# A change to a kernel

A Trainium2 kernel in raw Bass. Each change is traced through the code before it is run; then its result is given, and at the end why.

## The inputs

From the reference program:

~~~python
D_MODEL = 1024
BATCH = 1
SEQ = 512
DEPTH = 1
HEAD_DIM = 64
NSA_HEADS = 8
NSA_KV_GROUPS = 2
NSA_HPG = NSA_HEADS // NSA_KV_GROUPS
CMP_BLOCK = 32
CMP_STRIDE = 16
CMP_HIDDEN = 256
SEL_BLOCK = 64
SEL_TOPK = 16
NSA_WINDOW = 512
Q_BLOCK = 128
FORCE_SCORE = 1e6
DIL_GROUPS = ((128, 1), (512, 4), (2048, 16))
DIL_HPG = 4
DIL_HEADS = DIL_HPG * len(DIL_GROUPS)
DIL_BLOCK = 128
D_FF = -(-8 * D_MODEL // (3 * 256)) * 256
NSA_Q = NSA_HEADS * HEAD_DIM
NSA_KV = 3 * 2 * NSA_KV_GROUPS * HEAD_DIM
NSA_GATE = NSA_HEADS * 3
DIL_QKV = 3 * DIL_HEADS * HEAD_DIM
MERGE_GATE = 2 * D_MODEL
IN_SPLITS = tuple(int(c) for c in np.cumsum([NSA_Q, NSA_KV, NSA_GATE, DIL_QKV]))
D_IN = NSA_Q + NSA_KV + NSA_GATE + DIL_QKV + MERGE_GATE
NSA_OUT = NSA_HEADS * HEAD_DIM
DIL_OUT = DIL_HPG * HEAD_DIM
N_ALIBI = NSA_HEADS + DIL_HEADS
EPS = 1e-6
NEG_INF = -1e30
TINY = 1e-30
kernel_name = "hybrid_nsa_dilated_alibi_trunk"
_drawn_inputs = setup_inputs
def setup_inputs(seed: int = 0) -> dict:
    key = jax.random.key(seed)
    ks = jax.random.split(key, 16)
    def nrm(k, shape, fan):
        return jax.random.normal(k, shape, jnp.float32) * (fan ** -0.5)
    def gain(k, shape):
        return 1.0 + 0.01 * jax.random.normal(k, shape, jnp.float32)
    return {
        "x": jax.random.normal(ks[0], (BATCH, SEQ, D_MODEL), jnp.float32),
        "norm_mix": gain(ks[1], (DEPTH, D_MODEL)),
        "w_in": nrm(ks[2], (DEPTH, D_MODEL, D_IN), D_MODEL),
        "pe_k": 0.1 * jax.random.normal(ks[3], (DEPTH, CMP_BLOCK, HEAD_DIM), jnp.float32),
        "pe_v": 0.1 * jax.random.normal(ks[4], (DEPTH, CMP_BLOCK, HEAD_DIM), jnp.float32),
        "w_ck1": nrm(ks[5], (DEPTH, CMP_BLOCK * HEAD_DIM, CMP_HIDDEN), CMP_BLOCK * HEAD_DIM),
        "w_ck2": nrm(ks[6], (DEPTH, CMP_HIDDEN, HEAD_DIM), CMP_HIDDEN),
        "w_cv1": nrm(ks[7], (DEPTH, CMP_BLOCK * HEAD_DIM, CMP_HIDDEN), CMP_BLOCK * HEAD_DIM),
        "w_cv2": nrm(ks[8], (DEPTH, CMP_HIDDEN, HEAD_DIM), CMP_HIDDEN),
        "w_up_nsa": nrm(ks[9], (DEPTH, NSA_OUT, D_MODEL), NSA_OUT),
        "w_up_dil": nrm(ks[10], (DEPTH, DIL_OUT, D_MODEL), DIL_OUT),
        "w_out": nrm(ks[11], (DEPTH, D_MODEL, D_MODEL), D_MODEL),
        "norm_ffn": gain(ks[12], (DEPTH, D_MODEL)),
        "w_ffn_in": nrm(ks[13], (DEPTH, D_MODEL, 2 * D_FF), D_MODEL),
        "w_ffn_out": nrm(ks[14], (DEPTH, D_FF, D_MODEL), D_FF),
        "norm_final": gain(ks[15], (D_MODEL,)),
    }
def setup_inputs(seed=0):
    import zlib
    import numpy as np
    out = dict(_drawn_inputs(seed))
    spreads = {}
    factors = {'norm_mix': 8.0, 'pe_k': 8.0, 'pe_v': 10.514, 'norm_ffn': 33.077, 'norm_final': 32.717}
    for name, (base, spread) in spreads.items():
        noise = np.random.default_rng([zlib.crc32(name.encode()), seed]).standard_normal(out[name].shape)
        drawn = base * np.exp(spread * noise) if base else spread * noise
        out[name] = __import__('jax').numpy.asarray(drawn.astype(out[name].dtype))
    for name, factor in factors.items():
        out[name] = (out[name] * factor).astype(out[name].dtype)
    return out
~~~

## The kernel

This version passes the check below. Parts that the changes do not touch are left out, as marked.

~~~python
from contextlib import ExitStack
import concourse.bass as bass
from concourse import mybir
F32 = mybir.dt.float32
F32R = mybir.dt.float32r
I32 = mybir.dt.int32
ALU = mybir.AluOpType
ACT = mybir.ActivationFunctionType
AX = mybir.AxisListType
P = 128
D = 1024
S = 512
KC = D // P
TT = S // P
HD = 64
NH = 8
NG = 3
# ... lines 18 to 26 stand in the diff
PARTS_ORDER = (0, 2, 1, 6, 3, 7, 4, 8, 5, 9, 10)
SUMS_ORDER = (2, 3, 4, 5, 6, 7)
BY_POOL = 2
A_BESIDE = {0: (("sums", 2),), 1: (("parts", 6),), 2: (("parts", 3), ("sums", 3)), 3: (("parts", 7),),
            4: (("parts", 4), ("sums", 4)), 5: (("parts", 8),), 6: (("parts", 5), ("sums", 5)), 7: (("parts", 9),),
# ... lines 32 to 42 left out
QSCALE = HD ** -0.5
# ... lines 44 to 48 left out
VA_N = 280
U_CMP, U_QB, U_KB, U_VB, U_QA, U_KA, U_VA, U_GM, U_UP, U_WO, U_IN = 0, 1, 4, 7, 10, 12, 13, 14, 22, 26, 30
SLOT = KC * VA_N
TILES = [(u, a) for u in range(U_UP) for a in range(4 if u in (7, 8, 9, 13) else 2)]
FIRST_TILE = {u: TILES.index((u, 0)) for u in range(U_UP)}
# ... lines 54 to 69 left out
def schedule():
# ... lines 71 to 106 left out
    halves = []
# ... lines 108 to 117 left out
    halves = [(n, 4 * h) for n in tile for h in range(2)]
# ... lines 119 to 173 left out
def trunk(nc, x, norm_mix, w_in, pe_k, pe_v, w_ck1, w_ck2, w_cv1, w_cv2, w_up_nsa, w_up_dil,
          w_out, norm_ffn, w_ffn_in, w_ffn_out, norm_final, out, scratch):
    with ExitStack() as ctx:
        def sem(name):
            return ctx.enter_context(nc.semaphore(name))
        def at(name, shape, offset, dt=F32):
            return nc.alloc_sbuf_tensor_at(name, [P, *shape], dt, offset=offset)
        A = BASE
# ... lines 182 to 184 left out
        C = B + 6 * 4 * SLOT
        Dd = C + 16384
        G = Dd + 36864
        H = G + 4 * 4400
# ... lines 189 to 232 left out
        cvec = at("cvec", [48], G + 15360)
# ... lines 234 to 243 left out
        rrow = at("rrow", [S], H + 12288)
# ... lines 245 to 253 left out
        hhi, hlo = (at(f"h_{k}", [KC, S], Dd + o, F32R) for k, o in (("hi", 0), ("lo", 16384)))
# ... lines 255 to 283 left out
        gs = at("gate_scaled", [2, S], H + 4096)
# ... lines 285 to 292 left out
        thi = at("t_hi", [4, 4, 256], C, F32R)
        tlo = at("t_lo", [4, 4, 256], A + 45056, F32R)
        t7 = at("t_sums", [4, 4, 256], A + 45056)
# ... lines 296 to 299 left out
        ps = [twin[i // 2][:, i % 2, :] for i in range(8)]
# ... lines 301 to 307 left out
        hi_done, lo_done, w_used = sem("hi_done"), sem("lo_done"), sem("w_used")
# ... lines 309 to 314 left out
        r_ready, r_spread, rrow_ready, ones_ready = (
            sem(k) for k in ("r_ready", "r_spread", "rrow_ready", "ones_ready"))
# ... lines 317 to 331 left out
            sem(k) for k in ("cs_ready", "cs_added", "cs_sub", "cs_exp", "cp_ready", "ct_ready", "pct_ready"))
        cbias_ready, vc_zeroed, vc_ready = (sem(k) for k in ("cbias_ready", "vc_zeroed", "vc_ready"))
        gate_tanh, gate_ready = sem("gate_tanh"), sem("gate_ready")
        s_ready, s_max, s_exp, p_ready, t_ready, t_evac, o_ready, y_evac = (
# ... lines 336 to 342 stand in the diff
        ab_ready, m_sum, m_hi, m_lo = (sem(k) for k in ("ab_ready", "m_sum", "m_hi", "m_lo"))
        wo_ready, x2_sum, x2_ss, h_turned, h_hi, h_lo = (
            sem(k) for k in ("wo_ready", "x2_sum", "x2_ss", "h_turned", "h_hi", "h_lo"))
        gu_ready, g_scaled, gu_tanh, gt_mul, gu_free = (
            sem(k) for k in ("gu_ready", "g_scaled", "gu_tanh", "gt_mul", "gu_free"))
# ... lines 348 to 357 left out
        def split_part(u):
            first = 16 if u == U_IN else 0
            return slice(first, first + unit_parts(u)[1])
        def unit_used(u):
# ... lines 362 to 367 left out
            if u < U_IN - 1:
# ... lines 369 to 372 left out
        def a_sums_of(eng, p, done, count):
            dst = a_added[p]
            eng.wait_ge(gu_free, 2 * p + 4)
            eng.tensor_tensor(dst[:, 0], a_quarter(p, 1, 0), a_quarter(p, 1, 1), ALU.add).then_inc(done, 1)
            eng.tensor_tensor(dst[:, 1], a_quarter(p, 1, 0), a_quarter(p, 0, 0), ALU.subtract).then_inc(done, 1)
            eng.wait_ge(done, count + 2)
            eng.tensor_tensor(dst[:, 2], dst[:, 1], a_quarter(p, 1, 1), ALU.add).then_inc(done, 1)
            eng.wait_ge(done, count + 3)
            eng.tensor_tensor(dst[:, 3], a_quarter(p, 0, 1), dst[:, 2], ALU.subtract).then_inc(done, 1)
# ... lines 382 to 409 left out
        def _(sp_):
            w_in_v = w_in[0].rearrange("(k p) n -> p k n", p=P)
            def load(u):
                if u >= 2:
                    sp_.wait_ge(lo_done, u - 1)
                full = raw_full[u % 2]
                if u < U_UP:
                    dst = slot_view(raw, u, KC, VA_N if u == U_VA else 256)
# ... lines 418 to 424 left out
                    else:
                        c = C_KC if u == U_CMP else C_QB + 256 * (u - U_QB) if u < U_QA else C_GM + 256 * (u - U_GM)
                        for k in (0, 4):
                            sp_.dma_start(dst[:, k:k + 4, :], w_in_v[:, k:k + 4, c:c + 256]).then_inc(full, 16)
                        return
                    for a, b, c in cuts:
                        sp_.dma_start(dst[:, :, a:b], w_in_v[:, :, c:c + b - a]).then_inc(full, 16)
                elif u < U_WO:
                    cols = slice(256 * (u - U_UP), 256 * (u - U_UP) + 256)
                    dst = slot_view(raw, u, 6, 256)
                    for t in range(2):
                        src = w_up_nsa[0, 256 * t:256 * t + 256, cols].rearrange("(j d) n -> d j n", d=HD)
                        sp_.dma_start(dst[HD * t:HD * t + HD, 0:4, :], src).then_inc(full, 16)
                    src = w_up_dil[0, :, cols].rearrange("(t p) n -> p t n", p=P)
                    sp_.dma_start(dst[:, 4:6, :], src).then_inc(full, 16)
                else:
                    dst = slot_view(raw, u, 2, D)
                    for k in range(2):
                        r = 256 * (u - U_WO) + P * k
                        sp_.dma_start(dst[:, k, :], w_out[0, r:r + P, :]).then_inc(full, 16)
# ... lines 445 to 498 left out
            def load_in(s, j, count):
                sp_.wait_ge(lo_done, count)
                dst = slot_view(raw, s, KC, 256)
# ... lines 502 to 508 left out
            sp_.dma_start(x2_rows, x2[:]).then_inc(x2_out, 16)
# ... lines 510 to 512 left out
            def load_out(n):
                if n < 2:
                    sp_.wait_ge(lo_done, U_IN + FT - 1 + n)
# ... lines 516 to 521 left out
            for n in range(OUT_N):
                load_out(n)
                if n == 12:
                    sp_.wait_ge(x2_out, 16)
# ... lines 526 to 540 left out
        def _(pool):
            steps = [0]
            def link(ins):
                steps[0] += 1
                ins.then_inc(pool_step, 1)
                pool.wait_ge(pool_step, steps[0])
# ... lines 547 to 559 left out
            pool.wait_ge(n_turned, KC)
# ... lines 561 to 574 left out
            for r in range(4):
                rows = slice(CMP * r, CMP * r + CMP)
                pool.tensor_copy(vcst[rows, r, :, :], vc[rows, :, :]).then_inc(vc_ready, 1)
            for f in range(KC):
# ... lines 579 to 602 stand in the diff
                    pool.wait_ge(*multiplied(u - 2))
                pool.tensor_tensor(s7[s][:, 0], w[:, 0:4, P:256], w[:, 4:8, P:256], ALU.add).then_inc(s_sums, 1)
                pool.wait_ge(s_sums, 4 * k + 1)
                pool.tensor_tensor(s7[s][:, 1], s7[s][:, 0], w[:, 0:4, 0:P], ALU.subtract).then_inc(s_sums, 1)
                if u - 2 in SEVEN:
                    pool.wait_ge(m_done, 7 * sevens(u - 2) + 6)
                pool.tensor_tensor(s7[s][:, 2], w[:, 0:4, 0:P], w[:, 0:4, P:256], ALU.subtract).then_inc(s_sums, 1)
                pool.wait_ge(*multiplied(u - 2))
                pool.wait_ge(s_sums, 4 * k + 2)
                pool.tensor_tensor(s7[s][:, 3], w[:, 4:8, 0:P], s7[s][:, 1], ALU.subtract).then_inc(s_sums, 1)
            pool.wait_ge(m_done, 7 * sevens(FT - 2) + 7)
            a_sums_of(pool, 2, s_sums, 4 * N7)
            pool.wait_ge(m_done, 7 * len(SEVEN) - 1)
            a_sums_of(pool, 3, s_sums, 4 * N7 + 4)
            pool.memset(zeros[1].bitcast(F32), 0.0).then_inc(zeros_ready, 1)
            pool.wait_ge(parts_lo, PARTS_ORDER.index(8) + 1)
            pool.memset(zeros[0].bitcast(F32), 0.0).then_inc(zeros_ready, 1)
        @block.scalar
        def _(act):
# ... lines 622 to 632 left out
            def first_split_hi(q):
                part = slice(512 * q, 512 * q + 512)
                act.wait_ge(first_raw[q], 16)
                act.copy(whi[0][:, part], raw[0][:, part]).then_inc(hi_done if q == 3 else first_hi, 1)
            def second_split_hi(h):
                part = slice(1024 * h, 1024 * h + 1024)
# ... lines 639 to 647 left out
            def turned_hi(k):
                act.wait_ge(n_turned, k + 1)
                act.activation(nhi[:, k, :], ps[k % 4][:], ACT.Copy, scale=cvec[:, k:k + 1]).then_inc(n_hi, 1)
# ... lines 651 to 670 left out
            def tile(n):
# ... lines 672 to 679 left out
                elif by_act(n):
# ... lines 681 to 683 left out
                    if u == U_VA:
                        act.activation(gate[:, a, :], b[:, 256:VA_N], ACT.Tanh, scale=rhalf[:, 0, a:a + 1]).then_inc(gate_tanh, 1)
                        if a == 0:
                            act.wait_ge(v_rows_out[1], 16)
                    dst = va[:, a, :] if u == U_VA else vb[:, 0, a, :] if u == U_VB else vnat[u - U_VB - 1][:, a, :]
                    act.activation(dst, b[:, 0:256], ACT.Copy, scale=st[:, 3, a:a + 1]).then_inc(tile_evac_act, 1)
            def gate_of_merge(n):
                act.wait_ge(tile_evac_dve, evac_count(n))
                f = 2 * (TILES[n][0] - U_GM) + TILES[n][1]
                act.activation(gm[:, f, :], gm[:, f, :], ACT.Tanh, scale=0.5).then_inc(gm_tanh, 1)
            def cmp_hidden():
                act.wait_ge(h_ready, 1)
                act.activation(th[:], ps[2][:, 0:CH], ACT.Tanh, scale=0.5).then_inc(h_tanh, 1)
# ... lines 697 to 786 left out
            for f in range(KC):
# ... lines 788 to 791 left out
            for u in range(U_WO + 1, U_IN + 1):
                split_hi(u)
            def square_x2(t):
                act.wait_ge(x2_sum, 2 * t + 2)
# ... lines 796 to 801 stand in the diff
                    for k in range(4 * half, 4 * half + 4):
# ... lines 803 to 810 stand in the diff
                if u >= 2:
                    act.wait_ge(*multiplied(u - 2))
                else:
                    act.wait_ge(gu_ready, 1)
                act.copy(whi[s][:, 0:2048], raw[s][:, 0:2048]).then_inc(hi_done, 1)
            def plain_hi(u):
                s = u % 2
                act.wait_ge(raw_full[s], raw_count(U_IN + u))
                same = [v for v in SEVEN if v < u and v % 2 == s]
                if same:
                    act.wait_ge(m_done, 7 * sevens(same[-1]) + 3)
                w = slot_view(raw, s, KC, 256)
                act.copy(ahi7[s][0][:], w[:, :, 0:P]).then_inc(wa_hi, 1)
                act.copy(ahi7[s][1][:], w[:, 4:8, P:256]).then_inc(wa_hi, 1)
            def sums_hi(u, half):
# ... lines 826 to 829 left out
                pair = slice(2 * half, 2 * half + 2)
# ... lines 831 to 835 left out
                    act.wait_ge(u2_made, k)
                    act.wait_ge(g_sums, k)
                act.copy(m1u4u3[:, 0, :], ps[4 * (u % 2) + 1][:, 0:256]).then_inc(m1_out, 1)
            def tanh_gate(u):
# ... lines 840 to 866 stand in the diff
                    if u + 1 in SEVEN:
                        plain_hi(u + 1)
                        sums_hi(u + 1, 0)
                        sums_hi(u + 1, 1)
                elif u + 1 in SEVEN:
                    plain_hi(u + 1)
                    tanh_gate(u - 1)
                    sums_hi(u + 1, 0)
                    sums_hi(u + 1, 1)
                else:
                    tanh_gate(u - 1)
                    unit_hi(u + 1)
            def w_parts_hi(n):
                act.wait_ge(out_raw[n % 2], 16 * (n // 2 + 1))
                act.wait_ge(*slot_used(n))
                first = 1 if OUT_STEPS[n][2] else 0
                act.copy(w_block(out_whi, n)[:, first:4], w_block(raw, n)[:, first:4]).then_inc(wa_hi, 1)
# ... lines 884 to 888 left out
            def a_parts_hi(p):
                act.wait_ge(gu_free, 2 * p + 4)
                if p in (0, 2):
                    act.wait_ge(m_done, 7 * sevens(FT - 2) + 3)
                elif p == 1:
                    act.wait_ge(m_done, 7 * len(SEVEN) - 2)
                else:
                    act.wait_ge(m_done, 7 * len(SEVEN))
                if p == 10:
                    act.wait_ge(parts_lo, PARTS_ORDER.index(3) + 1)
                dst = a_parts[p][0]
                if p in (2, 3, 4, 5):
                    act.copy(dst[:, 0], a_quarter(p, 0, 0))
                    act.copy(dst[:, 1:3].rearrange("p b c -> p (b c)"), actt[:, 2 * p + 1, :]).then_inc(parts_hi, 1)
# ... lines 903 to 905 left out
            def a_sums_hi(p):
# ... lines 907 to 911 left out
                if p == 2:
                    act.wait_ge(m_done, 7 * len(SEVEN) - 1)
                elif p == 6:
                    act.wait_ge(parts_lo, PARTS_ORDER.index(4) + 1)
                elif p == 7:
                    act.wait_ge(parts_lo, PARTS_ORDER.index(5) + 1)
# ... lines 918 to 977 left out
            def final_scale(t):
# ... lines 979 to 981 left out
                act.activation(xg[:, t, :], xg[:, t, :], ACT.Copy, scale=st[:, 3, t:t + 1]).then_inc(fin_ready, 1)
# ... lines 983 to 995 left out
            act.activation(xg[:, 3, 0:512], xg[:, 3, 0:512], ACT.Copy, scale=st[:, 3, 3:4]).then_inc(fin_ready, 1)
# ... lines 997 to 999 left out
        def _(dve):
            steps = [0]
            def link(ins):
                steps[0] += 1
                ins.then_inc(dve_step, 1)
                dve.wait_ge(dve_step, steps[0])
            def split_lo(u):
                dve.wait_ge(hi_done, u + 1)
                n = unit_parts(u)[1]
                dve.tensor_tensor(wlo[u % 2][:, split_part(u)], raw[u % 2][:, 0:n], whi[u % 2][:, split_part(u)].bitcast(F32),
                                  ALU.subtract).then_inc(lo_done, 1)
# ... lines 1011 to 1023 left out
            def spread_r(norm, bank):
                dve.wait_ge(r_spread, norm + 1)
                dve.tensor_copy(rrow[:], ps[bank][:]).then_inc(rrow_ready, 1)
                dve.wait_ge(rrow_ready, norm + 1)
            dve.memset(ones[:], 1.0).then_inc(ones_ready, 1)
            dve.wait_ge(rows_turned, 1)
            dve.tensor_copy(cvec[:, 0:16], ps[4][:, 0:16]).then_inc(cvec_ready, 1)
            dve.wait_ge(cvec_ready, 1)
            def first_split_lo(q):
# ... lines 1033 to 1037 left out
                dve.tensor_tensor(wlo[0][:, part], raw[0][:, part], whi[0][:, part].bitcast(F32),
                                  ALU.subtract).then_inc(lo_done if q == 3 else first_lo, 1)
            def second_split_lo(h):
# ... lines 1041 to 1046 left out
                ins.then_inc(lo_done if h else second_lo, 1)
            def turned_x_lo(k):
                dve.wait_ge(n_hi, k + 1)
                dve.scalar_tensor_tensor(out=nlo[:, k, :], in0=ps[k % 4][:], scalar=cvec[:, k:k + 1],
                                         in1=nhi[:, k, :].bitcast(F32), op0=ALU.mult, op1=ALU.subtract).then_inc(n_lo, 1)
# ... lines 1052 to 1066 left out
            dve.tensor_copy(cvec[:, 16:48], ps[6][:, 0:32]).then_inc(codes_ready, 1)
# ... lines 1068 to 1121 left out
            def tile(n):
# ... lines 1123 to 1125 left out
                if u == U_CMP:
# ... lines 1127 to 1129 left out
                    dst = ctmp[:, a, :].rearrange("p (s q c) -> p c q s", s=2, q=8)
# ... lines 1131 to 1135 left out
                elif not by_act(n):
                    dve.wait_ge(tile_ready, n - 1)
                    src, row = ps[TILE_BANK[n]][:], rrow[:]
                    if u < U_VB:
                        g = (u - U_QB) % 3
                        dst = (qb if u < U_KB else kb)[:, 2 * g + a, :]
                        if g:
                            dst = dst.rearrange("p (r t) -> p r t", r=4)
                            src, row = (v.rearrange("p (t r) -> p r t", r=4) for v in (src, row))
                    elif u < U_KA:
                        dst = qa[:, 2 * (u - U_QA) + a, :]
                    elif u == U_KA:
                        if a == 0:
                            dve.wait_ge(v_rows_out[0], 16)
                        dst = ka[:, a, :]
                    else:
                        dst = gm[:, 2 * (u - U_GM) + a, :]
                    scale = QSCALE if u < U_KB or U_QA <= u < U_KA else 1.0
# ... lines 1154 to 1243 left out
            def cmp_scores():
                dve.wait_ge(cs_ready, 1)
                dve.wait_ge(cbias_ready, 1)
                for i in range(TT):
                    dst, bias = (v[:, i].rearrange("p (g j) n -> p j g n", g=2) for v in (sc, cbias))
# ... lines 1249 to 1255 left out
                dve.tensor_tensor(s3, s3, cst[:, 0].unsqueeze(2).to_broadcast([P, 32, CMP]),
                                  ALU.subtract).then_inc(cs_sub, 1)
# ... lines 1258 to 1283 left out
            def scale(n):
# ... lines 1285 to 1308 left out
            def y_split_lo(part):
                for k in ((0, 1), (2,))[part]:
                    a, b, src = ((4, 6, yb[:]), (0, 3, ya[:, 0:3, :]), (3, 4, ya[:, 3:4, :]))[k]
                    dve.wait_ge(y_hi, k + 1)
                    dve.tensor_tensor(ylo[:, a:b, :], src, yhi[:, a:b, :].bitcast(F32), ALU.subtract).then_inc(y_lo, 1)
            for job, n in SCHEDULE:
# ... lines 1315 to 1336 left out
                elif job == "parts_of_k":
                    dve.wait_ge(k_hi, 1)
                    dve.tensor_tensor(khl[:, 1], ka[:], khl[:, 0].bitcast(F32), ALU.subtract).then_inc(k_lo, 1)
                elif job == "parts_of_q":
                    dve.wait_ge(q_hi, n + 1)
                    dve.tensor_tensor(qhl[n % 2][:, 1], qa[:, n], qhl[n % 2][:, 0].bitcast(F32), ALU.subtract).then_inc(q_lo, 1)
# ... lines 1343 to 1357 left out
            for f in range(KC):
# ... lines 1359 to 1361 left out
                if f == 0:
                    dve.wait_ge(gm_tanh, 2 * KC)
                if f >= 2:
                    dve.wait_ge(m_hi, f - 1)
                    dve.wait_ge(m_lo, f - 1)
# ... lines 1367 to 1375 left out
            dve.sem_inc(gu_free, 2)
# ... lines 1377 to 1393 left out
            def unit_lo(u):
                s = u % 2
                dve.wait_ge(hi_done, U_IN + u + 1)
                dve.tensor_tensor(wlo[s][:, 0:2048], raw[s][:, 0:2048], whi[s][:, 0:2048].bitcast(F32),
                                  ALU.subtract).then_inc(lo_done, 1)
            def plain_lo(u):
# ... lines 1400 to 1402 left out
                dve.tensor_tensor(alo7[s][0][:], w[:, :, 0:P], ahi7[s][0][:].bitcast(F32), ALU.subtract).then_inc(wa_lo, 1)
                dve.wait_ge(wa_hi, 2 * k + 2)
                dve.tensor_tensor(alo7[s][1][:], w[:, 4:8, P:256], ahi7[s][1][:].bitcast(F32), ALU.subtract).then_inc(wa_lo, 1)
            def sums_lo(u, half):
                s, pair = u % 2, slice(2 * half, 2 * half + 2)
                if half:
                    dve.wait_ge(hi_done, U_IN + u + 1)
                else:
                    dve.wait_ge(s_hi, sevens(u) + 1)
                dve.tensor_tensor(slo7[s][:, pair], s7[s][:, pair], shi7[s][:, pair].bitcast(F32),
                                  ALU.subtract).then_inc(lo_done if half else s_lo, 1)
            def halves(v):
                return v.rearrange("p (b c) -> p b c", b=2)
            def up_sum(u):
                return halves(twin[2 * (u % 2) + 1].rearrange("p b c -> p (b c)")[:, 256:768])
# ... lines 1418 to 1422 left out
            def u4u3_sums(u):
# ... lines 1424 to 1428 left out
                dve.tensor_tensor(m1u4u3[:, 1:3, :], halves(ps[a + 3][:]),
                                  u2s[:].unsqueeze(1).to_broadcast([P, 2, 256]), ALU.add).then_inc(u4u3_made, 1)
            def scaled_gate(u):
                s = u % 2
                if u in SEVEN:
                    k = sevens(u)
                    dve.wait_ge(u4u3_made, k + 1)
                    dve.wait_ge(m_done, 7 * k + 7)
                    gate = halves(ps[4 * s][:])
                    dve.tensor_tensor(gate, gate, m1u4u3[:, 0:2, :], ALU.add).then_inc(g_sums, 1)
                    dve.wait_ge(g_sums, k + 1)
                    dve.tensor_tensor(gs[:, s, :], ps[4 * s][:], rrow[:], ALU.mult).then_inc(g_scaled, 1)
                    dve.tensor_tensor(up_sum(u), up_sum(u), m1u4u3[:, 2:3, :].to_broadcast([P, 2, 256]),
                                      ALU.add).then_inc(up_sums, 1)
                else:
                    dve.wait_ge(gu_ready, plains(u) + 2)
                    dve.tensor_tensor(gs[:, s, :], ps[4 * s][:], rrow[:], ALU.mult).then_inc(g_scaled, 1)
            def gated(u):
                s = u % 2
                dve.wait_ge(gu_tanh, u + 3)
                if u in SEVEN:
# ... lines 1450 to 1501 stand in the diff
                if OUT_STEPS[n][2]:
                    w, added, k = w_block(raw, n), w_added[n % 2], out_sevens(n)
                    dve.wait_ge(out_raw[n % 2], 16 * (n // 2 + 1))
                    dve.wait_ge(*slot_used(n))
                    dve.tensor_tensor(added[:, 0:2], w[:, 0:1].to_broadcast([P, 2, 256]), w[:, 1:3],
                                      ALU.subtract).then_inc(w_sums, 1)
                    dve.wait_ge(w_sums, 3 * k + 1)
                    dve.tensor_tensor(added[:, 2], w[:, 1], added[:, 1], ALU.subtract).then_inc(w_sums, 1)
                    dve.wait_ge(w_sums, 3 * k + 2)
                    dve.tensor_tensor(added[:, 3], w[:, 3], added[:, 2], ALU.subtract).then_inc(w_sums, 1)
                first = 1 if OUT_STEPS[n][2] else 0
                dve.wait_ge(wa_hi, 2 * N7 + n + 1)
                dve.tensor_tensor(w_block(wlo, n)[:, first:4], w_block(raw, n)[:, first:4],
                                  w_block(out_whi, n)[:, first:4].bitcast(F32), ALU.subtract).then_inc(wa_lo, 1)
                if OUT_STEPS[n][2]:
                    dve.wait_ge(s_hi, N7 + k + 1)
                    sums = [r[n % 2][:, 1024:2048].rearrange("p (b c) -> p b c", b=4) for r in (out_whi, wlo)]
                    dve.tensor_tensor(sums[1], added[:], sums[0].bitcast(F32), ALU.subtract).then_inc(s_lo, 1)
            def a_parts_lo(p):
                dve.wait_ge(parts_hi, PARTS_ORDER.index(p) + 1)
                hi, lo = a_parts[p]
                if p in (2, 3, 4, 5):
                    dve.tensor_tensor(lo[:, 0], a_quarter(p, 0, 0), hi[:, 0].bitcast(F32), ALU.subtract)
                    dve.tensor_tensor(lo[:, 1:3].rearrange("p b c -> p (b c)"), actt[:, 2 * p + 1, :],
                                      hi[:, 1:3].rearrange("p b c -> p (b c)").bitcast(F32),
                                      ALU.subtract).then_inc(parts_lo, 1)
                else:
                    dve.tensor_tensor(lo[:].rearrange("p b c -> p (b c)"),
                                      actt[:, 2 * p:2 * p + 2, :].rearrange("p k n -> p (k n)"),
                                      hi[:].rearrange("p b c -> p (b c)").bitcast(F32), ALU.subtract).then_inc(parts_lo, 1)
            def a_sums_lo(p):
                k = SUMS_ORDER.index(p)
                dve.wait_ge(sums_hi_done, k + 1)
                hi, lo = a_sums[p]
                dve.tensor_tensor(lo[:], a_added[p][:], hi[:].bitcast(F32), ALU.subtract).then_inc(sums_lo_done, 1)
# ... lines 1537 to 1568 left out
            dve.wait_ge(m_done, 7 * sevens(FT - 2) + 7)
# ... lines 1570 to 1573 left out
            dve.wait_ge(m_done, 7 * len(SEVEN) - 2)
# ... lines 1575 to 1639 left out
            def gained(t, first, cols=slice(0, 512)):
                dve.wait_ge(x3_sum, X3_BASED + first)
# ... lines 1642 to 1665 left out
        def _(pe):
            def split_product(dst, w, x_, start, stop):
                pe.matmul(dst, w[0], x_[0], start=start, stop=False)
                pe.matmul(dst, w[0], x_[1], start=False, stop=False)
                return pe.matmul(dst, w[1], x_[0], start=False, stop=stop)
# ... lines 1671 to 1691 left out
            def compression_tiles():
                for k in range(KC):
# ... lines 1694 to 1701 left out
                    if k == 6:
                        pe.wait_ge(lo_done, 1)
# ... lines 1704 to 1719 left out
            def tile(n, steps=range(KC)):
                u, a = TILES[n]
                bank = TILE_BANK[n]
                if steps[0] == 0:
                    if a == 0:
# ... lines 1725 to 1727 left out
                        else:
                            pe.wait_ge(lo_done, u + 1)
# ... lines 1730 to 1939 left out
            for f in range(KC):
# ... lines 1941 to 1943 left out
                if f % 2 == 0:
                    pe.wait_ge(hi_done, u + 1)
                    pe.wait_ge(lo_done, u + 1)
# ... lines 1947 to 1949 left out
                for k, (lo, hi) in ((1, (4, 6)), (0, (0, 4))):
                    if f == 0 and k:
                        pe.wait_ge(y_lo, 2)
                    for c in range(lo, hi):
                        if f == 0 and c == 3:
                            pe.wait_ge(y_lo, 3)
                        ins = split_product(ps[2 * (f % 2) + k][:], [v[:, c, P * (f % 2):P * (f % 2) + P] for v in w],
                                            (yhi[:, c, :], ylo[:, c, :]), c == lo, c == hi - 1)
                ins.then_inc(ab_ready, 1)
            def to_tokens(act_pairs, w_pairs, tiles, first, last, done, between=None, halves=(0, 1), ended=()):
                for t in tiles:
                    for half in halves:
                        for k in range(2):
                            ins = split_product(
                                ps[2 * t + half][:], [v[:, k, P * t:P * t + P] for v in act_pairs],
                                [v[:, k, 512 * half:512 * half + 512] for v in w_pairs],
                                first and k == 0, (last or (t, half) in ended) and k == 1)
                        if last:
                            ins.then_inc(done, 1)
                    if between and t:
                        between(t - 1)
                return ins
            def w_out_unit(c, tiles, between=None):
                return to_tokens([v[:, 2 * c:2 * c + 2, :] for v in (mhi, mlo)],
                                 [slot_view(r, U_WO + c, 2, D) for r in (whi, wlo)], tiles, c == 0, c == 3,
                                 wo_ready, between)
# ... lines 1976 to 1979 left out
            for c in range(4):
                pe.wait_ge(m_hi, 2 * c + 2)
                pe.wait_ge(m_lo, 2 * c + 2)
                pe.wait_ge(hi_done, U_WO + c + 1)
                pe.wait_ge(lo_done, U_WO + c + 1)
                if c == 0:
                    w_out_unit(c, (2, 3))
                    pe.wait_ge(m_sum, KC)
                ins = w_out_unit(c, range(2 if c == 0 else TT), turn_x2 if c == 3 else None)
                if c < 3:
                    ins.then_inc(w_used, 1)
            pe.sem_inc(gu_ready, 1)
# ... lines 1992 to 1997 stand in the diff
                            if half == 0 and k % 4 == 0:
                                pe.wait_ge(h_lo, ready if k or ready == TT else ready - 1)
                            w = [r[0][:, split_part(U_IN)].rearrange("p (k n) -> p k n", k=KC)[:, k, P * half:P * half + P]
                                 for r in (whi, wlo)]
                            ins = split_product(ps[half][:, tokens], w, (hhi[:, k, tokens], hlo[:, k, tokens]),
                                                k == 0, k == KC - 1)
                        if ready == TT and half == 0:
                            turn_x2(TT - 1)
                ins.then_inc(gu_ready, 1)
            def plain_unit(u, between=None):
                s = u % 2
# ... lines 2009 to 2019 stand in the diff
                k, s = sevens(u), u % 2
                a = 4 * s
                early, late = slice(0, 256), slice(256, 512)
                def product(bank, c, w, x_):
                    for j in range(4):
                        ins = split_product(ps[bank][:, c:c + 256], [v[:, j, :] for v in w], [v[:, j, :] for v in x_],
# ... lines 2026 to 2031 left out
                def turned(lo, tokens):
                    return [v[:, lo:lo + 4, tokens] for v in (hhi, hlo)]
                def mixed(b):
                    return [v[:, T_AT[b]] for v in (thi, tlo)]
# ... lines 2036 to 2049 stand in the diff
                product(a, 256, summed(3), turned(4, late))
            ffn_first()
            plain_unit(1, lambda: spread_r(1, 2))
            for u in range(2, FT):
                if u in SEVEN:
# ... lines 2055 to 2057 left out
            def a_block(p, i, k):
                return [v[:, QUARTERS[p].index((i, k))] for v in a_parts[p]]
# ... lines 2060 to 2067 left out
            def then_zeros(n, at_w):
                first = hi_at[n % 2] + at_w
                return span[:, first:2 * zeros_at[1] - first].rearrange("p (b c) -> p b c", b=2)[:, :, 0:256]
# ... lines 2071 to 2073 left out
            def out_product(places, act_pair, w_pair, opening, last):
                for t, (bank, cols) in enumerate(places):
                    act_t, dst = [v[:, P * t:P * t + P] for v in act_pair], ps[bank][:, cols]
                    if opening is not None and (t == 0 or bank != places[0][0]):
                        opened(bank, act_t[0], opening)
                    else:
                        pe.matmul(dst, act_t[0], w_pair[0], start=False, stop=False)
                    pe.matmul(dst, act_t[0], w_pair[1], start=False, stop=False)
                    ins = pe.matmul(dst, act_t[1], w_pair[0], start=False, stop=last and t == 1)
                return ins
            def out_ready(n):
                half, p, seven = OUT_STEPS[n]
                pe.wait_ge(wa_lo, 2 * N7 + n + 1)
                pe.wait_ge(parts_lo, PARTS_ORDER.index(p) + 1)
                if seven:
                    pe.wait_ge(sums_lo_done, SUMS_ORDER.index(p) + 1)
# ... lines 2090 to 2158 left out
            pe.wait_ge(gu_free, 23)
            for n in range(OUT_N - 2):
                if n == 2:
                    pe.wait_ge(gu_free, 24)
# ... lines 2163 to 2208 left out
~~~

## The check

Each version is built for the chip and then run in the instruction-level simulator with its race detector on. The run must end, and the outputs must be finite and agree with the reference within bounds. A version can fail by a data race, a semaphore race, a deadlock, NaN or inf, wrong values, a read of memory that it has not written, or a refusal by the build. The simulator fills memory that was never written with NaN and refuses most reads of bytes that still belong to an earlier tile. The race detector takes semaphore waits and drains, with what follows from them, as order. Queue order serves between TensorE's matmuls and transposes, except in the row-tile case below; on another engine it does not order a compute instruction's write after an earlier compute instruction's read, whatever the distance. It also counts as data races, when nothing orders them, two engines on one PSUM bank and 32-partition quadrant, reads included; two matmuls from different row tiles of one tiling mode into one bank and quadrant; and two Pool instructions in which different Q7 cores both read or both write the same 16 partitions, the cores being counted from each operand's start partition. A wait on an engine's compute instruction covers its earlier compute instructions. Most reads of SBUF or PSUM bytes last written under another tensor's name are refused, padding included.

## Change 1, to the kernel above

~~~diff
--- before.py
+++ after.py
@@ -18,9 +18,13 @@
 DIL = (1, 4, 16)
 FF = 2816
 FT = FF // P
-SEVEN = tuple(range(5, 22))
+SEVEN = tuple(range(3, 22))
 N7 = len(SEVEN)
 T_AT = (1, 2, 3, 0)
+QUARTER_AT = ((T_AT[1], T_AT[0]), (T_AT[3], T_AT[2]))
+MADE_ORDER = (2, 0, 1, 3)
+LOW_ORDER = (3, 1, 0, 2)
+NT = 0
 OUT_STEPS = tuple((0, p, p in (2, 3, 4, 5)) for p in (0, 1, 2, 6, 3, 7, 4, 8, 5, 9, 10)) + tuple(
     (1, p, p in (2, 3, 4, 5, 6, 7)) for p in (2, 3, 4, 5, 6, 7, 8, 9, 10, 0, 1))
 OUT_N = len(OUT_STEPS)
@@ -336,7 +340,7 @@
             sem(k) for k in ("s_ready", "s_max", "s_exp", "p_ready", "t_ready", "t_evac", "o_ready", "y_evac"))
         k_hi, k_lo, q_hi, q_lo = (sem(k) for k in ("k_hi", "k_lo", "q_hi", "q_lo"))
         y_hi, y_lo = sem("y_hi"), sem("y_lo")
-        t_made, t1_made, t_hi, t_lo, x2_out = (sem(k) for k in ("t_made", "t1_made", "t_hi", "t_lo", "x2_out"))
+        h_copied, t_made, t_hi, t_lo, x2_out = (sem(k) for k in ("h_copied", "t_made", "t_hi", "t_lo", "x2_out"))
         wa_hi, wa_lo, s_sums, m_done, s_hi, s_lo, m1_out, u2_made, u4u3_made, g_sums, up_sums = (
             sem(k) for k in ("wa_hi", "wa_lo", "s_sums", "m_done", "s_hi", "s_lo", "m1_out", "u2_made", "u4u3_made",
                              "g_sums", "up_sums"))
@@ -579,24 +583,12 @@
                 pool.wait_ge(m_hi, f + 1)
                 pool.tensor_tensor(mlo[:, f, :], mt[:, f % 2, 2, :], mhi[:, f, :].bitcast(F32),
                                    ALU.subtract).then_inc(m_lo, 1)
-            pool.wait_ge(h_lo, 2 * TT)
-            pool.wait_ge(lo_done, U_IN + 3)
-            h_f, l_f = hhi[:].bitcast(F32), hlo[:].bitcast(F32)
-            first, second = slice(0, 4), slice(4, 8)
-            early, late = slice(0, 256), slice(256, 512)
-            link(pool.tensor_tensor(t7[:, T_AT[2]], h_f[:, second, late], h_f[:, first, late], ALU.subtract))
-            link(pool.tensor_tensor(t7[:, T_AT[2]], t7[:, T_AT[2]], l_f[:, second, late], ALU.add))
-            pool.tensor_tensor(t7[:, T_AT[2]], t7[:, T_AT[2]], l_f[:, first, late], ALU.subtract).then_inc(t_made, 1)
-            pool.wait_ge(t_made, 1)
-            link(pool.tensor_tensor(t7[:, T_AT[1]], t7[:, T_AT[2]], h_f[:, first, early], ALU.add))
-            pool.tensor_tensor(t7[:, T_AT[1]], t7[:, T_AT[1]], l_f[:, first, early], ALU.add).then_inc(t_made, 1)
-            pool.wait_ge(t_made, 2)
-            link(pool.tensor_tensor(t7[:, T_AT[3]], h_f[:, second, early], t7[:, T_AT[1]], ALU.subtract))
-            pool.tensor_tensor(t7[:, T_AT[3]], t7[:, T_AT[3]], l_f[:, second, early], ALU.add).then_inc(t_made, 1)
             for u in SEVEN:
                 k, s = sevens(u), u % 2
                 w = slot_view(raw, s, KC, 256)
                 pool.wait_ge(raw_full[s], raw_count(U_IN + u))
+                if k == 0:
+                    pool.wait_ge(m_lo, KC)
                 if u - 2 in SEVEN:
                     pool.wait_ge(m_done, 7 * sevens(u - 2) + 5)
                 else:
@@ -796,6 +788,13 @@
                 if t:
                     act.wait_ge(x2_ss, t)
                 act.activation(sq[:], x2[:, t, :], ACT.Square, accum_out=st[:, 1, t:t + 1]).then_inc(x2_ss, 1)
+            def copy_h(t):
+                for half in range(2):
+                    dst = t7[:, QUARTER_AT[half][t // 2], :, P * (t % 2):P * (t % 2) + P]
+                    for k in range(4):
+                        ins = act.activation(dst[:, k, :], ps[2 * t + half][:, P * k:P * k + P], ACT.Copy,
+                                             scale=cvec[:, 8 + 4 * half + k:9 + 4 * half + k])
+                    ins.then_inc(h_copied, 1)
             for t in range(TT):
                 for half in range(2):
                     act.wait_ge(h_turned, 2 * t + half + 1)
@@ -803,8 +802,10 @@
                         ins = act.activation(hhi[:, k, P * t:P * t + P], ps[2 * t + half][:, P * (k % 4):P * (k % 4) + P],
                                              ACT.Copy, scale=cvec[:, 8 + k:9 + k])
                     ins.then_inc(h_hi, 1)
-                if 1 <= t < 3:
-                    square_x2(t - 1)
+                if t < 2:
+                    copy_h(t)
+                elif t == 2:
+                    square_x2(0)
             def unit_hi(u):
                 s = u % 2
                 act.wait_ge(raw_full[s], raw_count(U_IN + u))
@@ -840,27 +841,23 @@
                 s = u % 2
                 act.wait_ge(g_scaled, u + 1)
                 act.activation(tm[:, 0, :], gs[:, s, :], ACT.Silu).then_inc(gu_tanh, 1)
-            def part_of_t(n, b):
-                if b:
-                    act.wait_ge(t_made, n + 1)
-                else:
-                    act.wait_ge(t1_made, 3)
+            def mixed_hi(b):
+                act.wait_ge(t_made, MADE_ORDER.index(b) + 1)
                 act.copy(thi[:, T_AT[b]], t7[:, T_AT[b]]).then_inc(t_hi, 1)
+            copy_h(2)
             unit_hi(1)
+            copy_h(3)
+            square_x2(1)
             square_x2(2)
             square_x2(3)
             unit_hi(2)
+            act.wait_ge(x2_out, 16)
+            mixed_hi(2)
+            mixed_hi(0)
+            mixed_hi(1)
+            mixed_hi(3)
             tanh_gate(0)
-            tanh_gate(1)
-            unit_hi(3)
-            act.wait_ge(x2_out, 16)
-            part_of_t(0, 2)
-            part_of_t(1, 1)
-            tanh_gate(2)
-            unit_hi(4)
-            part_of_t(2, 3)
-            part_of_t(3, 0)
-            for u in range(4, FT):
+            for u in range(2, FT):
                 if u in SEVEN:
                     keep_m1(u)
                     tanh_gate(u - 1)
@@ -1450,52 +1447,44 @@
                     dve.wait_ge(up_sums, sevens(u) + 1)
                 up = up_sum(u) if u in SEVEN else halves(ps[4 * s + 1][:])
                 dve.tensor_tensor(halves(actt[:, u, :]), up, halves(tm[:, 0, :]), ALU.mult).then_inc(gu_free, 1)
+            def mixed(b):
+                if b == 2:
+                    dve.wait_ge(h_copied, 2 * TT)
+                a0, a1, op = ((T_AT[0], T_AT[1], ALU.subtract), (T_AT[2], T_AT[1], ALU.add),
+                              (T_AT[2], T_AT[0], ALU.subtract), (T_AT[3], T_AT[1], ALU.subtract))[b]
+                dve.tensor_tensor(t7[:, T_AT[b]], t7[:, a0], t7[:, a1], op).then_inc(t_made, 1)
+                dve.wait_ge(t_made, MADE_ORDER.index(b) + 1)
+            def mixed_lo(b):
+                at_b = T_AT[b]
+                dve.wait_ge(t_hi, NT + MADE_ORDER.index(b) + 1)
+                dve.tensor_tensor(tlo[:, at_b], t7[:, at_b], thi[:, at_b].bitcast(F32), ALU.subtract).then_inc(t_lo, 1)
             unit_lo(1)
+            mixed(2)
+            mixed(0)
+            mixed(1)
             dve.wait_ge(x2_ss, TT)
             rsqrt(st[:, 1, 0:4], st[:, 1, 4:8], st[:, 3, 0:4], st[:, 3, 4:8], (r_ready, 2))
             link(dve.tensor_scalar(rhalf[:, 1, :], st[:, 3, 0:4], 1.0, None, ALU.mult))
-            unit_lo(2)
+            mixed(3)
             spread_r(1, 2)
             scaled_gate(0)
+            unit_lo(2)
             gated(0)
-            scaled_gate(1)
-            gated(1)
-            unit_lo(3)
-            t1 = t7[:, T_AT[0]]
-            dve.tensor_tensor(t1, hhi[:, 0:4, 256:512].bitcast(F32), hhi[:, 0:4, 0:256].bitcast(F32),
-                              ALU.subtract).then_inc(t1_made, 1)
-            dve.wait_ge(t1_made, 1)
-            dve.tensor_tensor(t1, t1, hlo[:, 0:4, 256:512].bitcast(F32), ALU.add).then_inc(t1_made, 1)
-            dve.wait_ge(t1_made, 2)
-            dve.tensor_tensor(t1, t1, hlo[:, 0:4, 0:256].bitcast(F32), ALU.subtract).then_inc(t1_made, 1)
-            scaled_gate(2)
-            gated(2)
-            unit_lo(4)
-            dve.wait_ge(t_made, 3)
-            t_order = (2, 1, 3, 0)
-            def part_of_t_lo(n):
-                b = t_order[n]
-                dve.wait_ge(t_hi, n + 1)
-                at_b = T_AT[b]
-                dve.tensor_tensor(tlo[:, at_b], t7[:, at_b], thi[:, at_b].bitcast(F32), ALU.subtract).then_inc(t_lo, 1)
-            part_of_t_lo(0)
-            part_of_t_lo(1)
-            for u in range(4, FT):
+            for u in range(2, FT):
+                if u == 2:
+                    mixed_lo(LOW_ORDER[0])
                 scaled_gate(u - 1)
-                if u == 4:
-                    part_of_t_lo(2)
                 gated(u - 1)
                 if u + 1 in SEVEN:
                     plain_lo(u + 1)
-                    if u == 4:
-                        part_of_t_lo(3)
+                if u == 2:
+                    for b in LOW_ORDER[1:]:
+                        mixed_lo(b)
                 if u in SEVEN and u < FT - 1:
                     u2_sum(u)
                 if u + 1 in SEVEN:
                     sums_lo(u + 1, 0)
                     sums_lo(u + 1, 1)
-                elif u + 1 < FT:
-                    unit_lo(u + 1)
                 if u < FT - 1 and u in SEVEN:
                     u4u3_sums(u)
             def w_parts_lo(n):
@@ -1992,6 +1981,7 @@
             def ffn_first():
                 pe.wait_ge(hi_done, U_IN + 1)
                 pe.wait_ge(lo_done, U_IN + 1)
+                pe.wait_ge(h_copied, 2)
                 for tokens, ready in ((slice(0, 256), TT), (slice(256, S), 2 * TT)):
                     for half in range(2):
                         for k in range(KC):
@@ -2009,11 +1999,13 @@
                 pe.wait_ge(hi_done, U_IN + u + 1)
                 pe.wait_ge(lo_done, U_IN + u + 1)
                 pe.wait_ge(gu_free, u + 1)
+                if u == 1:
+                    pe.wait_ge(h_copied, 6)
                 for half in range(2):
                     for k in range(KC):
                         w = [slot_view(r, s, KC, 256)[:, k, P * half:P * half + P] for r in (whi, wlo)]
                         ins = split_product(ps[4 * s + half][:], w, (hhi[:, k, :], hlo[:, k, :]), k == 0, k == KC - 1)
-                        if between and half == 0 and k == 4:
+                        if between and half == 1 and k == 0:
                             between()
                 ins.then_inc(gu_ready, 1)
             def seven_unit(u):
@@ -2036,14 +2028,16 @@
                 pe.wait_ge(wa_lo, 2 * k + 2)
                 pe.wait_ge(gu_free, u + 1)
                 product(a + 1, 0, plain(0, 4), turned(0, early))
-                pe.wait_ge(t_lo, 3)
+                pe.wait_ge(t_lo, NT + 1)
                 product(a + 2, 256, [v[s][1][:] for v in (ahi7, alo7)], mixed(3))
                 product(a, 0, plain(4, 8), turned(4, early))
                 pe.wait_ge(s_lo, k + 1)
-                pe.wait_ge(t_lo, 4)
+                pe.wait_ge(t_lo, NT + 2)
                 pe.wait_ge(m1_out, k + 1)
                 product(a + 1, 256, summed(1), mixed(1))
+                pe.wait_ge(t_lo, NT + 3)
                 product(a + 3, 0, summed(0), mixed(0))
+                pe.wait_ge(t_lo, NT + 4)
                 pe.wait_ge(hi_done, U_IN + u + 1)
                 pe.wait_ge(lo_done, U_IN + u + 1)
                 product(a + 3, 256, summed(2), mixed(2))
~~~

### Trace

1. The diff, hunk by hunk.
- Constants: SEVEN starts at 3 and N7 becomes 19. QUARTER_AT = ((2,1),(0,3)), MADE_ORDER, LOW_ORDER and NT = 0 are new.
- Semaphores: t1_made is replaced by h_copied.
- Pool: the t7 block goes, with its waits on h_lo, lo_done U_IN+3 and t_made. An own wait on m_lo KC is added at k == 0.
- ACT: copy_h writes t7 from ps[2t+half] and increments h_copied. Calls for t = 0, 1 are inside the h loop, and square_x2 moves later.
- ACT: mixed_hi writes thi. The prologue is reordered and the loop starts at u = 2.
- DVE: mixed works in place on t7, mixed_lo writes tlo, and the loop starts at u = 2.
- PE: waits on h_copied 2 and 6, spread_r moves to half 1, k 0, and t_lo waits run 1 to 4.

2. Algebra. Call first-early A (slot 2), first-late B (slot 1), second-early C (slot 0) and second-late D (slot 3).
- The old targets: slot T_AT[2]=3 is D−B, slot T_AT[1]=2 is D−B+A, slot T_AT[3]=0 is C−(D−B+A), slot T_AT[0]=1 is B−A.
- mixed(2): slot3 = slot3 − slot1 = D−B.
- mixed(0): slot1 = slot1 − slot2 = B−A.
- mixed(1): slot2 = slot3 + slot2 = D−B+A.
- mixed(3): slot0 = slot0 − slot2.
All four match. The cvec column 8+4·half+k equals that of the hhi writer. Each mixed is followed by an own wait on t_made.

3. Do ACT and DVE meet on banks 2t+half? The hlo writer (h_lo) is among the left-out DVE lines 1377 to 1393. The printed analogue, turned_x_lo, waits `n_hi` and then reads `ps[k % 4]`. The reference to `h_lo, 2 * TT` shows eight increments, one per (t, half), parallel to h_hi. In the new ACT order, h_hi(0,0) and h_hi(0,1) are followed by copy_h(0), which reads ps[0] and ps[1] with no wait at all. No ACT wait on h_lo appears in copy_h or before it. If DVE forms hlo from the PSUM bank after h_hi 1, its read of ps[0] is unordered against copy_h(0), and the diff adds no DVE wait on h_copied before `mixed(2)`. The Trainium skill, PSUM — Partial Sum Buffer, states that ScalarE and VectorE reads of one bank and quadrant collide. The source operand of the hlo writer is not printed, so this stays a strong suspicion and not a finding from printed lines.

4. copy_h(2) and copy_h(3) against DVE. ACT waits h_turned up to 8 and, in unit_hi(1), raw_full and `gu_ready, 1`. That count is met by `pe.sem_inc(gu_ready, 1)`, which precedes ffn_first's h_lo waits. copy_h(2) therefore has no path from h_lo 5 or 6. copy_h(3) comes directly after h_hi 8 plus one weight copy, with no path from h_lo 7 or 8. The suspicion of step 3 holds for all eight banks.

5. PE overwrites, ffn_first. It writes ps[0] and ps[1]. `pe.wait_ge(h_copied, 2)` covers copy_h(0). turn_x2(3) is issued inside ffn_first after half 0, and copy_h(0) needs only h_turned 2, so no cycle arises. ACT's wait on h_turned 7 is met once PE passes h_lo 4.

6. PE overwrites, plain_unit(1). It writes ps[4] and ps[5], covered by `h_copied, 6`. spread_r(1, 2) writes ps[2], read by copy_h(1) at counts 3 and 4, also under 6. Banks 6 and 7 are next written by seven_unit(3) (a = 4). That unit waits wa_lo from plain_lo(3), which DVE issues after `h_copied, 2 * TT`. Closed.

7. Deadlock in the prologue. plain_unit(1) waits gu_free 2 (the sem_inc), lo_done 32 (unit_lo(1), after unit_hi(1)) and h_copied 6. spread_r on PE needs r_ready from DVE's rsqrt, which needs x2_ss 4.
- ACT reaches square_x2(3) after copy_h(3) without PE help.
- DVE's mixed(2) needs h_copied 8, which is available.
- unit_hi(2) waits multiplied(0), from ffn_first, which is independent.
- tanh_gate(0) comes after mixed_hi(3), which needs t_made 4. DVE gives that before scaled_gate(0).
- gated(0) waits gu_tanh 3, which follows.
No cycle is found here.

8. The u = 2 trip. ACT takes the elif branch: plain_hi(3), tanh_gate(1), sums_hi(3,·). DVE runs mixed_lo(3) (t_hi 4), scaled_gate(1), gated(1), plain_lo(3), mixed_lo(1,0,2), then sums_lo(3). t_lo counts 1 to 4 map to b = 3, 1, 0, 2, matching PE's mixed(3), (1), (0), (2). Pool at u = 3 waits multiplied(1), from plain_unit(1), which has finished. The removed `elif` unit_lo is never needed, as u+1 ≥ 3 is always in SEVEN below FT. lo_done keeps one increment per unit through sums_lo(·,1).

9. t7 and tlo alias. mixed_lo writes tlo over t7 in place after t_hi covers ACT's read of that slot. mixed(3) read slot 2 earlier on DVE, and its own t_made 4 wait orders it before the later write.

10. What held A+45056 before t7? t7's first write has moved from after `h_lo, 2*TT` and `lo_done, U_IN + 3` to just after h_turned 2. The earlier tenant is in left-out lines. turn_x2(0) runs inside w_out unit c = 3, while matmuls for later tiles still read mhi, mlo, whi and wlo. If any of those lie there, copy_h(0) races. The layout is not printed, so this cannot be decided.

11. thi at C. mixed_hi follows `x2_out, 16` as before. The last square_x2 read of x2 precedes it on ACT, as does unit_hi(2). In the old order tanh_gate(0) waited g_scaled, which followed DVE's `x2_ss, TT`. Now mixed_hi(2) waits only t_made 1, and mixed(2) is issued before DVE's x2_ss wait. square_x2(3) waits x2_ss 3, which leaves its own read of x2[:, 3] uncovered until t_made 4. The x2_out wait suggests that thi overlays x2. Size fits: x2 is 4·1024·4 = 16384 bytes, equal to Dd − C. mixed_hi(2) writes slot 3, the last 4096 bytes, the same bytes as x2[:, 3, :]. Its waits are x2_out, t_made 1 and those in unit_hi(2). None derives from x2_ss 4, unless the x2_out DMA or multiplied(0) does, and ffn_first has no x2_ss wait. That is a write after a read on ACT, held only by queue order, which the check does not accept. It rests on x2 lying at C, which is left out.

12. Pool. With the h_lo wait gone, the first s7 writes rest on m_lo 8, raw_full and multiplied(1). multiplied(1) follows PE's h_lo waits, so this is covered.

13. Weighing. The values, counts and liveness close. Three orderings do not close on printed lines. First met is copy_h(0) reading banks 0 and 1 with no order against the hlo split. Then comes the early t7 write, and last the thi write over square_x2(3)'s read. The hlo source and the layout are unprinted, so none of these is certain. All three point the same way, and the forecast is a data race.

Verdict before the run: it fails with a data race (chance of passing: 17 in 100).

### Result

The version failed with a data race.

~~~text
PsumBankConflict: PSUM bank conflict (core 0): DVE READ(bank0) and the earlier Activation READ(bank0) both use PSUM bank 0, partitions 0-31, and nothing orders them: the earlier instruction is Activation instruction #290 and engine DVE is only synchronized with Activation instructions through #282.
Prior Instruction I-1299 : ACT Activation out=[dt.float32@t_sums_201_set+2816:[[4096, 128], [1, 128]]] in=[dt.float32@bank0_set+384:[[1024, 128], [1, 128]], 0, dt.float32@cvec_105_set+11:[[48, 128], [1, 1]], 0] func=ActivationFunctionType.Copy  update:S[h_copied]++1
Current Instruction I-2738 : DVE TensorScalarPtr wait:S[h_hi]>=1 out=[dt.float32r@h_lo_126_set:[[4096, 128], [1, 128]]] in=[dt.float32@bank0_set:[[1024, 128], [1, 128]], dt.float32@cvec_105_set+8:[[48, 128], [1, 1]], dt.float32@h_hi_125_set:[[4096, 128], [1, 128]]] op0=AluOpType.mult reverse0=False op1=AluOpType.subtract reverse1=False apply_transpose=False is_tensor_scalar_addr=False is_scalar_tensor_tensor=True is_tensor_tensor_scan=False negate_second_output=False 
~~~

## Trying a fix

Step 3 found it: Activation #290 is copy_h(0)'s last bank-0 read, unordered against DVE's `h_lo` split after `h_hi` 1; Activation is covered only through #282. Step 4 extends this to other banks. Step 11's likely x2/thi overlap needs `x2_ss` 4 too.

~~~diff
--- before.py
+++ after.py
@@ -791,4 +791,5 @@
             def copy_h(t):
                 for half in range(2):
+                    act.wait_ge(h_lo, 2 * t + half + 1)
                     dst = t7[:, QUARTER_AT[half][t // 2], :, P * (t % 2):P * (t % 2) + P]
                     for k in range(4):
@@ -853,4 +854,5 @@
             unit_hi(2)
             act.wait_ge(x2_out, 16)
+            act.wait_ge(x2_ss, TT)
             mixed_hi(2)
             mixed_hi(0)
~~~

Each copy now follows the DVE split of its own bank. Those splits wait for `h_hi` increments already issued, and no printed cycle arises. The `x2_ss` wait follows square_x2(3), so Activation can meet it. The main remaining risk is the early t7 write: the earlier tenant of A + 45056 is unprinted, and PE may still read it. The left-out DVE order is a smaller risk. Chance of passing: 71 in 100.

The patched version passed the check.

The run confirms that the `h_lo` wait ends the bank conflict and that no deadlock follows; the patched version was not run on a chip. The patch cures the fault and gives up ScalarE's freedom to copy a bank before DVE has split it. The `x2_ss` wait rests on an unprinted overlap, which the try calls likely, and was not tested alone. The early t7 write, which the forecast feared, drew no report.

## Why change 1 failed

The rule comes from the message and from the Trainium skill, PSUM — Partial Sum Buffer: two engines on one bank and quadrant at the same time collide, even when both read. In the passing kernel ScalarE last read the bank in the instruction carrying `then_inc(h_hi, 1)`, so the DVE wait covered every read. A chip would be harmed whenever the two reads overlap: the same page reports status 1004 and wrong data for colliding readers (not run).

The trace in hindsight. The forecast of a data race was right. Step 3 decided it. It inferred the left-out `hlo` writer from `turned_x_lo`, and the message confirms the wait on `h_hi` and the read of bank 0. Step 4 extended this to all eight banks; only bank 0 is reported, and the others were not tested alone. Step 4 places copy_h(3) directly after `h_hi` 8 and one weight copy, but copy_h(2) stands between them too; its conclusion does not change. Step 6 says that `ps[2]` is read at counts 3 and 4, but copy_h(1) reads it under count 3, and count 4 stands for `ps[3]`; the wait for 6 covers both. Steps 10 and 11 rested on unprinted layout. The patched version closes step 11's gap with `act.wait_ge(x2_ss, TT)` before `mixed_hi(2)`; whether that race was real was not tested. The patched version keeps the t7 writes of step 10 inside the h loop, now behind `h_lo`, and passed, so no race was found there in that version. Steps 7, 8 and 12 leaned on the left-out `multiplied`.

To carry over. When a change adds an access to a PSUM bank after the increment that hands the bank to another engine, check that a semaphore orders the new access against that engine's accesses to the same bank and quadrant. Either side may wait for the other. Reads by ScalarE and VectorE of one bank and quadrant need an order too.
